# A change to a kernel

A Trainium2 kernel in raw Bass. Each change is traced through the code before it is run; then its result is given, and at the end why.

## The inputs

From the reference program:

~~~python
D_MODEL = 1024
BATCH = 1
SEQ = 512
DEPTH = 1
CHUNK = 64
N_META = 16
PAD = CHUNK - N_META
A_KDIM = 128
A_HEADS = D_MODEL // A_KDIM
A_FDIM = A_HEADS * A_KDIM
A_WIDTH = D_MODEL // 2
A_VDIM = A_WIDTH // A_HEADS
POOL_WINDOWS = (2, 4, 8, 16)
B_GROUPS = 4
B_WIDTH = D_MODEL // 2
B_GDIM = B_WIDTH // B_GROUPS
N_BRANCH = 2
SPLITS = (A_FDIM, 2 * A_FDIM, 2 * A_FDIM + A_WIDTH, 2 * A_FDIM + 2 * A_WIDTH,
          2 * A_FDIM + 2 * A_WIDTH + B_WIDTH, 2 * A_FDIM + 2 * A_WIDTH + B_WIDTH + D_MODEL)
IN_COLS = 2 * A_FDIM + 2 * A_WIDTH + B_WIDTH + N_BRANCH * D_MODEL
D_FF = ((8 * D_MODEL // 3 + 127) // 128) * 128
CONV_W = 3
EPS = 1e-6
DEPTH_2 = 2
HEAD_DIM = 64
N_Q_HEADS = 12
N_KV_HEADS_A = 4
N_MEM_HEADS = 4
N_MEM = 256
MIX_WIDTH = (N_Q_HEADS + N_MEM_HEADS) * HEAD_DIM
W_IN_A = (N_Q_HEADS + 2 * N_KV_HEADS_A + N_MEM_HEADS) * HEAD_DIM
W_IN_B = (3 * N_Q_HEADS + N_MEM_HEADS) * HEAD_DIM
WINDOW = 128
BLOCK = 128
GRID_W = 64
NA_ROWS_MAX = 8
NA_COLS = 16
def setup_inputs(seed=0):
    out = dict(first_inputs(seed))
    for name, value in second_inputs(seed + 1).items():
        if name != "x":
            out[name + "_2"] = value
    return out
def setup_inputs(seed=0):
    import zlib
    import numpy as np
    out = dict(_drawn_inputs(seed))
    spreads = {}
    factors = {'b_f': 8.0,
     'head_norm_g': 2.733,
     'conv_b': 8.0,
     'norm_mix_2': 6.479,
     'norm_ffn_2': 2.726,
     'norm_mem_2': 8.0,
     'norm_final_2': 2.875,
     'sink_a_2': 4.831}
    for name, (base, spread) in spreads.items():
        noise = np.random.default_rng([zlib.crc32(name.encode()), seed]).standard_normal(out[name].shape)
        drawn = base * np.exp(spread * noise) if base else spread * noise
        out[name] = __import__('jax').numpy.asarray(drawn.astype(out[name].dtype))
    for name, factor in factors.items():
        out[name] = (out[name] * factor).astype(out[name].dtype)
    return out
~~~

## The kernel

This version passes the check below. Parts that the changes do not touch are left out, as marked.

~~~python
from contextlib import ExitStack
import concourse.bass as bass
from concourse import mybir
from concourse.alu_op_type import AluOpType as ALU
ACT = mybir.ActivationFunctionType
AX = mybir.AxisListType
F32 = mybir.dt.float32
F32R = mybir.dt.float32r
U8 = mybir.dt.uint8
P = 128
D = 1024
KD = D // P
SEQ = 512
META = 16
T1 = META + SEQ
# ... lines 16 to 21 stand in the diff
CHUNKS = SEQ // P
PADC = 16
WINDOWS = (2, 4, 8, 16)
# ... lines 25 to 33 left out
GRID_R, GRID_C = 8, 64
BC = GRID_C // 4
# ... lines 36 to 39 left out
    at, n = {}, 0
# ... lines 41 to 43 left out
        at[name] = n
# ... lines 45 to 48 left out
    at, n = {}, 0
    for name, width in (("ident", P), ("ones", P), ("eps", 1), ("slopes", QH), ("pair_ones", P), ("restart", T1),
                        ("first_counts", 64)):
        at[name] = n
# ... lines 53 to 55 left out
def build(nc, t):
    pc, cc = columns(), constant_columns()
    ctx = ExitStack()
    with ctx:
        def sem(name):
            return ctx.enter_context(nc.semaphore(name))
        fixed = [(nc.sbuf_usable_end - nc.sbuf_bytes_remaining + 31) // 32 * 32]
        def sb(at, name, shape, dt=F32):
            size = 1 if dt == U8 else 4
            for n in shape[1:]:
                size *= n
            x = nc.alloc_sbuf_tensor_at(name, shape, dt, offset=at[0])
            at[0] += (size + 31) // 32 * 32
            return x
# ... lines 70 to 76 stand in the diff
        carrier = sb(fixed, "carrier", [P, 1])
        tiny = sb(fixed, "tiny", [P, 1])
        minus = sb(fixed, "minus", [P, 4])
        tails = [fixed[0] + 4 * SLOT * i + 4 * UNIT for i in (0, 1, 4, 5)]
        raw = [sb(fixed, f"raw{i}", [P, SLOT]) for i in range(2)]
        w_at = [fixed[0] + 4 * SLOT * i for i in range(2)]
        w_hi = [sb(fixed, f"w_hi{i}", [P, SLOT], F32R) for i in range(2)]
        w_lo = [sb(fixed, f"w_lo{i}", [P, SLOT], F32R) for i in range(2)]
        H = sb(fixed, "H", [P, KD, T1])
        z_hi = sb(fixed, "z_hi", [P, KD, T1], F32R)
        z_lo = sb(fixed, "z_lo", [P, KD, T1], F32R)
        region = fixed[0]
        at = [region]
        qf = sb(at, "qf", [P, 2 * HEADS, T1])
# ... lines 91 to 94 left out
        V = sb(at, "V", [P, CHUNKS, WIDTH])
        V0 = sb(at, "V0", [META, WIDTH])
        scratch = at[0]
        at = [first_rows]
# ... lines 99 to 104 left out
        at = [scratch]
# ... lines 106 to 110 left out
        mask_rows = nc.alloc_sbuf_tensor_at("mask_rows", [P, LEVELS * P], F32, offset=at[0])
        pool_a = sb(at, "pool_a", [P, PADC + T1])
        pool_b = sb(at, "pool_b", [P, PADC + T1])
        at = [scratch + 5 * 4 * T1]
# ... lines 115 to 117 left out
        at = [region + 2 * HEADS * 4 * T1]
        mix_hi = sb(at, "mix_hi", [P, KD, T1], F32R)
        mix_lo = sb(at, "mix_lo", [P, KD, T1], F32R)
        at = [region]
# ... lines 122 to 132 left out
        at = [k_lo_unused]
# ... lines 134 to 141 left out
        at = [scratch + 5 * 4 * T1]
# ... lines 143 to 152 left out
        at = [region]
# ... lines 154 to 167 left out
        at = [fixed[0] - 2 * 4 * KD * T1]
        ls_third = sb(at, "ls2", [P, 4, 3 * P])
        last_bias = sb(at, "bias2", [P, GRID_R * (48 + 32 + 32)])
        bias = [(first_bias, sb([(spare_bias, early_con)[l]], f"bias1_{l}", [P, GRID_R * (48 + 32 + 32)]), last_bias)
                for l in range(2)]
        pts = [sb(at, f"pts{i}", [P, 3 * P]) for i in range(2)]
        assert at[0] <= fixed[0]
        pin_hi, pin_lo = ([sb([region + slot * 4 * T1], f"pin_{kind}{g}", [P, T1], F32R) for g, slot in enumerate(slots)]
                          for kind, slots in (("hi", (1, 3, 6, 11)), ("lo", (2, 5, 7, 15))))
        at = [scratch]
        lf = sb(at, "lf", [P, T1])
        kk = sb(at, "kk", [P, T1])
# ... lines 180 to 186 stand in the diff
        sc0 = sb(at, "sc0", [META, META])
        st = sb(at, "st", [P, 4, VD])
        dec = sb(at, "dec", [P, 4])
        vh = sb(at, "vh", [P, CHUNKS, VD])
# ... lines 191 to 193 left out
        B = sb(at, "B", [P, T1])
        ps = [ctx.enter_context(nc.psum_tensor(f"ps{i}", [P, 2, 512], F32)) for i in range(4)]
        def out528(i):
            return ps[i][:, :, 0:HALF]
        def two(x):
            return x.rearrange("p (b n) -> p b n", b=2)
        ident = con[:, cc["ident"]:cc["ident"] + P]
# ... lines 201 to 205 left out
            return par[:, bass.ds(pc[name] + i, 1)]
        def halves(x, l):
            h = 2 ** l
# ... lines 209 to 216 stand in the diff
        ident_loaded, meta_loaded, par_loaded = sem("ident_loaded"), sem("meta_loaded"), sem("par_loaded")
        const_loaded, late_loaded = sem("const_loaded"), sem("late")
        w_loaded = [sem("w_loaded0"), sem("w_loaded1")]
# ... lines 220 to 224 left out
        x_copied, meta_copied = sem("x_copied"), sem("meta_copied")
        lb_step = sem("lb_step")
        def stage(prefix, *names):
# ... lines 228 to 236 stand in the diff
        class Round:
            def __init__(self, sems, base):
                self.sems, self.base = sems, base
# ... lines 240 to 243 left out
        def rounds(prefix, *counts, start={}):
            sems = stage(prefix, *counts[0])
# ... lines 246 to 262 left out
        masks_ready = sem("masks_ready")
# ... lines 264 to 271 left out
        last = stage("last", "sq", "acc", "z", "turned", "rows", "add", "sum", "root", "inv", "out_dve", "out_pool", "out_act")
# ... lines 273 to 299 left out
        def x_of(h, l):
            return X[(LEVELS * h + l) % 3]
# ... lines 302 to 379 left out
        def _(sp):
# ... lines 381 to 397 left out
            sp.dma_start(mask_rows[:, :], t["level_masks"]).then_inc(late_loaded, 16)
# ... lines 399 to 447 left out
            def bias_load(h, r):
                sp.wait_ge(*atts[1].at("bias", h - 2))
# ... lines 450 to 485 left out
            sp.wait_ge(out_sent, 16 * CHUNKS)
        @block.gpsimd
        def _(pool):
# ... lines 489 to 502 left out
            pool.wait_ge(masks_ready, 1)
# ... lines 504 to 506 left out
            for g, w in enumerate(WINDOWS):
                pool.wait_ge(ps_free[g % 2], FREED["pinog"][g % 2] + 2 + g // 2)
# ... lines 509 to 524 left out
                pool.tensor_tensor(pin[:, g, PADC:], src[:, PADC:], pin[:, g, PADC:], ALU.subtract)\
                    .then_inc(pools["ready"], 1)
                pool.wait_ge(pools["ready"], g + 1)
            def head(h):
                pool.wait_ge(mx["o"], h + 1)
# ... lines 530 to 536 stand in the diff
                pool.tensor_tensor(lo, src, hi.bitcast(F32), ALU.subtract).then_inc(done, 1)
            for p in range(3):
                pool.wait_ge(oas["hi"], p + 5)
                low(qf[:, 4 * p, :], z_hi[:, p, :], z_lo[:, p, :], oas["lo"])
# ... lines 541 to 553 left out
            for l in range(2):
# ... lines 555 to 557 left out
                def biases(h, g, r):
                    if l == 0:
                        if h >= 3:
                            pool.wait_ge(*s.at("ls", 4 * h - 8))
                        pool.tensor_tensor(bias[l][r][:, 0:3 * P], att_con[:, 0:3 * P],
                                           con[:, bass.ds(cc["slopes"] + h, 1)].to_broadcast([P, 3 * P]),
                                           ALU.mult).then_inc(s["bias"], 1)
                    else:
# ... lines 566 to 568 left out
                        for v, (first, n) in enumerate(((1, 2), (0, 3), (0, 2))):
                            x0 = first * BC
                            mask = att_con[:, 3 * P + 48 * v + x0:3 * P + 48 * v + x0 + n * BC]
# ... lines 572 to 577 left out
                        x.then_inc(s["bias"], 1)
# ... lines 579 to 591 left out
        def _(act):
# ... lines 593 to 597 left out
            act.wait_ge(n1["clear"], 1)
# ... lines 599 to 623 left out
            act.activation(z_hi[:, :, 0:META], z_meta[:, :, :], ACT.Copy).then_inc(n1["hi"], 1)
# ... lines 625 to 643 left out
            def qf_step(h):
# ... lines 645 to 649 left out
                act.activation(two(qf[:, 2 * h + 1, :]), out528(1), ACT.Sigmoid, bias=vec("b_f", h))\
# ... lines 651 to 653 left out
            def logarithms(h):
                act.wait_ge(mx["scan"], h + 1)
                act.activation(lf[:, :], qf[:, 2 * h + 1, :], ACT.Ln, scale=lbc[:, 1, h:h + 1],
                               bias=lbc[:, 0, h:h + 1]).then_inc(mx["ln"], 1)
# ... lines 658 to 664 stand in the diff
            act.activation(lbc[:, 2:4, :], lbc[:, 0:2, :], ACT.Exp).then_inc(lb_step, 1)
            split_hi(n + 2, 0)
            act.wait_ge(lb_step, 10)
# ... lines 668 to 674 left out
            act.activation(V[:, 0:2, :], ps[2][:, :, :], ACT.Copy).then_inc(vs["act"], 1)
            split_hi(n + 5, 1)
            n = UNITS["pinog"]
            with act.Fori(0, 2) as i:
                for s in range(2):
                    split_hi(n + 2 * i + s + 2, s)
# ... lines 681 to 690 stand in the diff
                act.wait_ge(mx["kd_sub"], 2 * h + 2)
                act.activation(kd[:, :], kd[:, :], ACT.Exp).then_inc(mx["kd_exp"], 1)
                expo(h, 2)
            for j in range(4):
# ... lines 695 to 699 left out
                if j >= 2:
                    act.wait_ge(ps_free[s], FREED["pinog"][s] + 4)
# ... lines 702 to 705 left out
            def head(h):
# ... lines 707 to 711 left out
                act.activation(qe[:, :], A[:, META:], ACT.Exp).then_inc(mx["qe_exp"], 1)
                act.activation(dec[:, 0:3], A[:, META + P - 1:META + 3 * P:P], ACT.Exp).then_inc(mx["qe_exp"], 1)
# ... lines 714 to 734 left out
                act.activation(kdt[0:META, 0, :], ps[2][0:META, 1, 0:P], ACT.Copy).then_inc(mx["kdt"], 1)
                act.activation(kdt[:, 1:, :], chunked(ps[2][:, 1, P:], 3), ACT.Copy).then_inc(mx["kdt"], 1)
# ... lines 737 to 743 left out
            def taken(p):
                act.wait_ge(mx["o"], 2 * p + 3)
                act.activation(qf[:, 4 * p, META:], ps[3][:, 0, :], ACT.Copy).then_inc(mx["o_read"], 1)
                act.activation(qf[:, 4 * p, 0:META], ps[3][:, 1, 96:96 + META], ACT.Copy).then_inc(mx["o_read"], 1)
            def squared(p):
                act.wait_ge(mx["o_read"], 2 * p + 3)
                act.activation(qf[:, 4 * p + 1, :], qf[:, 4 * p, :], ACT.Square).then_inc(oas["sq"], 1)
            def inverse(p, i):
# ... lines 752 to 755 left out
                act.activation(qf[:, 4 * p + 2, :], qf[:, 4 * p + 2, :], ACT.Exp, scale=-0.5).then_inc(oas["inv"], 1)
# ... lines 757 to 759 left out
            for p in range(3):
                act.wait_ge(oas["z"], p + 1)
                act.activation(z_hi[:, p, :], qf[:, 4 * p, :], ACT.Copy).then_inc(oas["hi"], 1)
# ... lines 763 to 767 left out
            act.activation(z_hi[:, 3, :], qf[:, 12, :], ACT.Copy).then_inc(oas["hi"], 1)
# ... lines 769 to 778 left out
            def residual_squares(name, tokens, sems, g=None, g2=None, order=None):
                n, freed = UNITS[name], FREED[name]
                def one(m, s, width):
                    if sems:
                        act.wait_ge(ps_free[s], freed[s] + 2 + m // 2)
                        hi, x, square = z_hi[:, m, 0:tokens], h_tile(tokens, m), sq[s][:, 0:tokens]
                        if order:
                            z, x, square = (ur, vr)[s][:, 0:tokens], natural(x), blocked(square)
                            if m >= 2:
                                act.wait_ge(*sems.at("z_lo", m - 1))
                            act.activation(blocked(z), x, ACT.Identity, scale=g(m)).then_inc(sems["z"], 1)
                            act.wait_ge(*sems.at("z", m + 1))
                            act.activation(hi, z, ACT.Copy).then_inc(sems["z_hi"], 1)
                        elif g:
                            act.activation(hi, x, ACT.Identity, scale=g(m)).then_inc(sems["z_hi"], 1)
# ... lines 794 to 823 left out
            def merged_squares():
                n, freed, sums = UNITS["down_b"], FREED["down_b"], norm_a0
                for u, (kind, m) in enumerate(MERGED):
                    act.wait_ge(used, n + u + 3)
                    split_hi(n + u + 2, (n + u) % 2, WIDTHS[n + u + 2])
                    if kind == "down":
# ... lines 830 to 832 left out
                        act.activation(z_hi[:, m, 0:SEQ], x, ACT.Identity, scale=lbc[:, 4, m:m + 1])\
                           .then_inc(sums["z_hi"], 1)
# ... lines 835 to 927 left out
            def layer(l):
                n, freed = UNITS[f"qk{l}"], FREED[f"qk{l}"]
                queries, keys, s = 6, (2, 6)[l], atts[l]
# ... lines 931 to 972 left out
                def exps(h, r, memory, blocks):
                    for b in blocks:
                        lo, width = span(memory, b)
                        act.activation(ls(r, b)[:, lo:lo + width], ls(r, b)[:, lo:lo + width], ACT.Exp,
                                       bias=neg_max[r][:, b:b + 1], accum_out=row_sum[r][:, b:b + 1])\
                           .then_inc(s["exp"], 1)
                def copy(h, memory, b):
                    _, width = span(memory, b)
# ... lines 981 to 983 left out
                def step(h, r, n_, g):
# ... lines 985 to 988 left out
                    if mid:
                        act.wait_ge(*s.at("neg", h))
                        if l == 0 and not memory:
                            act.activation(sink_exp[(r + 2) % 3][:, :], neg_max[(r + 2) % 3][:, :], ACT.Exp,
                                           bias=vec("sink", h - 1))
# ... lines 994 to 1021 left out
        def _(dve):
            def split_lo(n, s, width=UNIT):
                dve.wait_ge(hi_done, n + 1)
                dve.tensor_tensor(w_lo[s][:, 0:width], raw[s][:, 0:width], w_hi[s][:, 0:width].bitcast(F32),
                                  ALU.subtract).then_inc(lo_done, 1)
            dve.memset(stat[:, 6, 0:1], 1.0).then_inc(n1["clear"], 1)
# ... lines 1028 to 1058 left out
            dve.tensor_tensor(z_meta[:, :, :], z_meta[:, :, :],
                              par[:, pc["norm1"]:pc["norm1"] + KD].rearrange("p (k o) -> p k o", o=1)
                                 .to_broadcast([P, KD, META]), ALU.mult).then_inc(n1["meta_z"], 1)
# ... lines 1062 to 1081 left out
            dve.tensor_tensor(lbc[:, 2, :], lb0, lb1, ALU.max).then_inc(lb_step, 1)
            dve.wait_ge(lb_step, 1)
            dve.tensor_tensor(lbc[:, 0, :], lb0, lbc[:, 2, :], ALU.subtract).then_inc(lb_step, 1)
            dve.tensor_tensor(lbc[:, 1, :], lb1, lbc[:, 2, :], ALU.subtract).then_inc(lb_step, 1)
# ... lines 1086 to 1119 left out
            n = UNITS["qf"]
            with dve.Fori(0, HEADS) as h:
                split_lo(n + 2 * h + 2, 0)
                dve.wait_ge(qs["sig"], h + 1)
                dve.tensor_tensor(two(qf[:, 2 * h, :]), out528(0), two(sig[:, :]), ALU.mult).then_inc(ps_free[0], 1)
                split_lo(n + 2 * h + 3, 1)
            def scan(h):
                dve.wait_ge(mx["ln"], h + 1)
                dve.tensor_tensor_scan(A[:, :], restart, lf[:, :], 0.0, ALU.mult, ALU.add).then_inc(mx["scan"], 1)
            def keys(h):
# ... lines 1130 to 1143 stand in the diff
            dve.wait_ge(lb_step, 5)
            dve.reciprocal(lbc[:, 1, :], lbc[:, 0, :]).then_inc(lb_step, 1)
            dve.wait_ge(lb_step, 6)
            dve.tensor_tensor(lbc[:, 0, :], lbc[:, 2, :], lbc[:, 1, :], ALU.mult).then_inc(lb_step, 1)
            dve.wait_ge(lb_step, 7)
            dve.tensor_scalar(lbc[:, 1, :], lbc[:, 0, :], -1.0, 1.0, ALU.mult, ALU.add).then_inc(lb_step, 1)
            dve.tensor_scalar(lbc[:, 2, :], lbc[:, 0, :], 1.0, -1.0, ALU.mult, ALU.add).then_inc(lb_step, 1)
            dve.tensor_tensor(lbc[:, 4, :], par[:, pc["final_g"]:pc["final_g"] + KD],
                              par[:, pc["mix_g"]:pc["mix_g"] + KD], ALU.mult).then_inc(lb_step, 1)
            split_lo(n + 2, 0)
            dve.wait_ge(lb_step, 10)
            keys(0)
# ... lines 1156 to 1161 stand in the diff
            n = UNITS["pinog"]
# ... lines 1163 to 1184 stand in the diff
                dve.tensor_tensor(two(og[:, j, :]), out528(s), two(og_sigma[s][:, :]), ALU.mult)\
                   .then_inc(ps_free[s], 1)
            gated(0)
            split_lo(n + 6, 0)
# ... lines 1189 to 1194 stand in the diff
            sub(0, 1)
            key_decays()
            sub(0, 2)
# ... lines 1198 to 1201 left out
            n = UNITS["gates"]
            dve.wait_ge(masks_ready, 1)
            dve.wait_ge(ps_free[0], FREED["gates"][0] + 1)
# ... lines 1205 to 1211 stand in the diff
                def take(h, l):
                    tt = turn_of(l)
# ... lines 1214 to 1229 stand in the diff
                    sub(h, 2)
                mul_right(0)
                mul_right(1)
                if h:
                    split_lo(n + 2 * h + 1, 1)
                dve.wait_ge(mx["qe_exp"], 2 * h + 1)
# ... lines 1236 to 1244 stand in the diff
                sub(h, 3)
                mul_right(2)
                take(h, 1)
                sub(h, 4)
# ... lines 1249 to 1251 left out
                sub(h, 5)
# ... lines 1253 to 1255 left out
                if h >= 6:
                    for g in (2 * h - 12, 2 * h - 11):
                        dve.wait_ge(oas["hi"], g + 1)
                        dve.tensor_tensor(pin_lo[g][:, :], pin[:, g, PADC:], pin_hi[g][:, :].bitcast(F32),
                                          ALU.subtract).then_inc(oas["pin_lo"], 1)
                take(h, 3)
                dve.tensor_tensor(sc0[:, :], s0[:, 0:META], ident[0:META, 0:META], ALU.mult).then_inc(mx["meta"], 1)
# ... lines 1263 to 1268 left out
                dve.wait_ge(mx["qe_exp"], 2 * h + 2)
                dve.tensor_copy(st[:, 0, :], ps[2][:, 0, 0:VD]).then_inc(mx["states"], 1)
                take_meta(3)
                for c in range(1, 4):
# ... lines 1273 to 1275 left out
                    x.then_inc(mx["states"] if c < 3 else mx["score_read"], 1)
                take(h, 4)
                mul_right(6)
                if h + 1 < HEADS:
                    dve.wait_ge(mx["sub"], (h + 1) * LEVELS)
                    scan(h + 1)
                    less_decay(h + 1)
                    dve.wait_ge(mx["less"], h + 2)
# ... lines 1284 to 1317 left out
            def residual(name, tokens, sems, g=None, twice=False, order_in=None, order_out=None):
# ... lines 1319 to 1336 left out
                if sems:
                    for m in range(8):
                        s = m % 2
                        add(m, s, m // 2)
                        if g:
                            lo, hi = z_lo[:, m, 0:tokens], z_hi[:, m, 0:tokens].bitcast(F32)
                            dve.wait_ge(ps_free[s], freed[s] + 2 + m // 2)
                            dve.wait_ge(*sems.at("z_hi", m + 1))
                            if order_out:
                                dve.tensor_tensor(lo, (ur, vr)[s][:, 0:tokens], hi, ALU.subtract)\
                                   .then_inc(sems["z_lo"], 1)
                            else:
                                dve.scalar_tensor_tensor(lo, h_tile(tokens, m), g(m), hi, ALU.mult, ALU.subtract)\
                                   .then_inc(sems["z_lo"], 1)
# ... lines 1351 to 1370 left out
            def memory_split():
                for k in range(KD):
                    dve.wait_ge(mem_hi, k + 1)
                    dve.scalar_tensor_tensor(mz_lo[:, k, :], turned_memory(k), vec("mem_g", k),
                                             mz_hi[:, k, :].bitcast(F32), ALU.mult, ALU.subtract).then_inc(mem_lo, 1)
            def merged_residual():
# ... lines 1377 to 1395 left out
                for u, (kind, m) in enumerate(MERGED):
# ... lines 1397 to 1401 left out
                    if kind == "down":
                        dve.wait_ge(*s.at("z_hi", m + 1))
                        dve.wait_ge(ps_free[i], freed[i] + 2 + m // 2)
                        dve.scalar_tensor_tensor(z_lo[:, m, 0:SEQ], h_tile(SEQ, m), lbc[:, 4, m:m + 1],
                                                 z_hi[:, m, 0:SEQ].bitcast(F32), ALU.mult, ALU.subtract)\
                           .then_inc(s["z_lo"], 1)
# ... lines 1408 to 1412 left out
                    elif m % 4 == 3:
                        dve.wait_ge(used, n + u + 3)
                        l, bank = m // 4, (3, 1)[m // 4]
                        dve.tensor_copy(mv[:, 2 * l:2 * l + 2, :], ps[bank][:, :, 0:NMEM]).then_inc(mem_values, 1)
# ... lines 1417 to 1436 left out
                    dve.tensor_tensor(tile, tile, ps[1][:, half, 0:HALF_SEQ], ALU.add).then_inc(last["add"], 1)
# ... lines 1438 to 1525 left out
            def layer(l):
# ... lines 1527 to 1529 left out
                def scaled(m):
                    s_, pair = m % 2, m // 2
# ... lines 1532 to 1550 left out
                for m in range(2 * pairs):
# ... lines 1552 to 1559 left out
                    if m == 4:
                        dve.wait_ge(*s.at("mk_hi", 1))
                        dve.tensor_tensor(mk_lo[:, :, :], mk_raw[:, MH * l:MH * l + MH, :], mk_hi[:, :, :].bitcast(F32),
                                          ALU.subtract).then_inc(s["mk_lo"], 1)
# ... lines 1564 to 1592 left out
                def copy(h, memory, b):
                    _, width = span(memory, b)
# ... lines 1595 to 1604 left out
                def front_blocks(h, blocks):
                    dve.wait_ge(*s.at("bias", h + 1))
# ... lines 1607 to 1613 left out
                def step(h, r, n_, g):
# ... lines 1615 to 1618 left out
                    if front:
                        dve.wait_ge(*s.at("t", 4 * h - 8))
                        if banded:
                            dve.wait_ge(*s.at("bias", h + 1))
                        scored(h, 0)
                    if back:
                        dve.wait_ge(*s.at("exp", 4 * h - 4))
# ... lines 1626 to 1633 left out
                    if done:
                        dve.wait_ge(*s.at("inv", h - 2))
                        dve.wait_ge(*s.at("y", 4 * h - 8))
                        dve.tensor_tensor(y_slot(h - 3), chunked(y_bank(r), 4),
                                          rsum[r][:, :].rearrange("p (c o) -> p c o", o=1)
                                                       .to_broadcast([P, 4, HD]), ALU.mult).then_inc(s["out"], 1)
# ... lines 1640 to 1672 left out
                for k in range(KD):
                    dve.wait_ge(*s.at("hi", k + 1))
                    dve.tensor_tensor(mix_lo[:, k, 0:SEQ], turn_bank(k), mix_hi[:, k, 0:SEQ].bitcast(F32),
                                      ALU.subtract).then_inc(s["lo"], 1)
# ... lines 1677 to 1684 left out
        def _(pe):
# ... lines 1686 to 1701 left out
            def gemm(name, tokens, count, hi, lo, kt=KD, tile_ready=None, outs_of=None, after_unit=None, in_unit=None):
                n, freed = UNITS[name], FREED[name]
                def pair(i, tile_ready):
                    for s in range(2):
                        pe.wait_ge(ps_free[s], freed[s] + 1 + i)
                        if outs_of:
                            outs = outs_of(s)
                        else:
                            outs = outs528(s) if tokens == T1 else [(ps[s][:, 0, 0:tokens], 0, tokens)]
                        if tile_ready:
                            pe.wait_ge(lo_done, n + 2 * i + s + 3)
                            for k in range(kt):
                                if s == 0:
                                    tile_ready(k)
                                x = products(s, k, 0, hi[:, k, :], lo[:, k, :], outs, k == 0, k == kt - 1)
                                if in_unit and s == 1 and k == 3:
                                    in_unit()
                        else:
                            pe.wait_ge(hi_done, n + 2 * i + s + 1)
                            for k in range(kt):
                                rounded(s, k, 0, hi[:, k, :], lo[:, k, :], outs, k == 0)
                            pe.wait_ge(lo_done, n + 2 * i + s + 3)
                            for k in range(kt):
                                x = rest(s, k, 0, hi[:, k, :], outs, k == kt - 1)
                        x.then_inc(used, 1)
                        if after_unit and tile_ready and s == 0:
                            after_unit()
                if tile_ready:
                    pair(0, tile_ready)
                    with pe.Fori(0, count - 1) as i:
                        pair(i + 1, None)
                else:
                    with pe.Fori(0, count) as i:
                        pair(i, None)
            def late_tile(s):
                return lambda k: pe.wait_ge(*s.at("z_lo", k + 1))
# ... lines 1738 to 1797 left out
            gemm("qf", T1, HEADS, z_hi, z_lo, KD, first_tile, None, turn_two, turn_last)
# ... lines 1799 to 1803 left out
            for i in range(4):
                pe.wait_ge(lo_done, n + i + 3)
                s = i % 2
                def value_products(into):
                    for kk_ in range(2):
                        k = 2 * i + kk_
                        for zz, ww, a, b in ((z_hi, w_hi, k == 0, False), (z_lo, w_hi, False, False),
                                             (z_hi, w_lo, False, k == KD - 1)):
                            for buf, bank, lo in into:
                                x = pe.matmul(buf[:, bank, :], zz[:, k, lo:lo + P],
                                              ww[s][:, kk_ * 512:(kk_ + 1) * 512], start=a, stop=b)
                    return x
                value_products(into)
                if i == 0:
# ... lines 1818 to 1830 stand in the diff
                    if i == 0 and h:
                        pe.wait_ge(pools["free"], min(h, 6 if h < 8 else 7))
                    pe.wait_ge(lo_done, n + 2 * h + i + 3)
                for kq in (k, k + 1):
                    x = products(i, kq, 0, z_hi[:, kq, :], z_lo[:, kq, :], outs528(i), kq == 0, kq == KD - 1)
# ... lines 1836 to 1857 stand in the diff
                pe.wait_ge(mx["mul_r"], h * LEVELS + l + 1)
                pe.wait_ge(mx["exp"], h * LEVELS + l + 1)
                scores(h, turn_of(l), x_of(h, l), l)
            def decayed_keys(h):
                pe.wait_ge(mx["kd_exp"], h + 1)
                pe.wait_ge(mx["score_read"], 9 * h + 6)
                pe.transpose(ps[2][0:META, 1, 0:P], kd[:, 0:META], ident)
                for c in range(1, 4):
                    x = pe.transpose(ps[2][:, 1, c * P:(c + 1) * P], kd[:, META + (c - 1) * P:META + c * P], ident)
                x.then_inc(mx["turn"], 1)
            def states(h):
                pe.wait_ge(mx["kdt"], 2 * h + 2)
                pe.wait_ge(mx["vh"], 2 * h + 2)
                pe.wait_ge(mx["score_read"], 9 * h + 7)
                for c in range(4):
                    lhs = kdt[0:META, 0, :] if c == 0 else kdt[:, c, :]
# ... lines 1874 to 1876 left out
            def outputs(h):
                pe.wait_ge(mx["meta"], 5 * h + 5)
                pe.wait_ge(mx["score_read"], 9 * h + 11)
# ... lines 1880 to 1899 left out
            for h in range(HEADS):
# ... lines 1901 to 1908 left out
                pe.wait_ge(mx["score_read"], 9 * h + 1)
# ... lines 1910 to 1973 left out
            gemm("out", T1, 4, mix_hi, mix_lo, KD, lambda k: pe.wait_ge(brs["lo"], k + 3))
# ... lines 1975 to 2113 left out
            def layer(l):
                if l == 0:
                    def first_ready(k):
                        pe.wait_ge(*norm_a0.at("z_lo", k + 1))
# ... lines 2118 to 2127 left out
                def scores(h, r, n_, b, kv):
                    memory = n_ >= QH
                    _, width = span(memory, b)
                    bank = banks(r + b)[:, 0:width]
# ... lines 2132 to 2172 left out
                def turn(h, r, memory, b):
                    _, width = span(memory, b)
                    lo = span(memory, b)[0]
                    pe.wait_ge(*s.at("exp", 4 * h + (b + 1)))
# ... lines 2177 to 2181 left out
                def values(h, r, memory, b, kv, n_):
                    _, width = span(memory, b)
# ... lines 2184 to 2225 left out
                gemm(f"out{l}", SEQ, 4, mix_hi, mix_lo, KD, lambda k: pe.wait_ge(*s.at("lo", k + 1)))
# ... lines 2227 to 2229 left out
def constants():
    import numpy as np
    cc = constant_columns()
    c = np.zeros((P, cc["all"]), np.float32)
    c[:, cc["ident"]:cc["ident"] + P] = np.eye(P)
    c[:, cc["ones"]:cc["ones"] + P] = 1
    c[:, cc["pair_ones"]:cc["pair_ones"] + P] = np.kron(np.eye(2), np.ones((VD, VD)))
    restart = np.ones(T1)
    restart[[0] + [META + P * i for i in range(CHUNKS)]] = 0
    c[:, cc["restart"]:cc["restart"] + T1] = restart
    counts = np.array([[1 / min(i + 1, w) for i in range(16)] for w in WINDOWS])
    c[:, cc["first_counts"]:cc["first_counts"] + 64] = counts.reshape(-1)
# ... lines 2242 to 2251 stand in the diff
    a = np.zeros((P, 3 * P + 3 * 48), np.float32)
    distance = np.abs(np.arange(P)[:, None] + P - np.arange(3 * P)[None, :])
    a[:, 0:3 * P] = np.where(distance <= P, distance, -1e3 * NEG)
    x = np.arange(48)[None, :]
    for v, b in enumerate((0, 1, 3)):
        column = BC * b + np.arange(P)[:, None] % BC
        start = np.clip(column - BC // 2, 0, GRID_C - BC)
        key = BC * (b - 1) + x
        a[:, 3 * P + 48 * v:3 * P + 48 * (v + 1)] = np.where((key >= start) & (key < start + BC), 0, NEG)
# ... lines 2261 to 2305 left out
~~~

## The check

Each version is built for the chip and then run in the instruction-level simulator with its race detector on. The run must end, and the outputs must be finite and agree with the reference within bounds. A version can fail by a data race, a semaphore race, a deadlock, NaN or inf, wrong values, a read of memory that it has not written, or a refusal by the build. The simulator fills memory that was never written with NaN and refuses most reads of bytes that still belong to an earlier tile.

## Change 1, to the kernel above

~~~diff
--- before.py
+++ after.py
@@ -16,6 +16,7 @@
 HALF = T1 // 2
 EPS = 1e-6
 HEADS = D // P
+KEYS = META + SEQ // 2
 VD = 64
 WIDTH = D // 2
 LEVELS = 7
@@ -70,7 +71,7 @@
         par = sb(fixed, "par", [P, pc["all"]])
         early_con = (fixed[0] + 4 * cc["pair_ones"] + 31) // 32 * 32
         con = sb(fixed, "con", [P, cc["all"]])
-        masks = sb(fixed, "masks", [P, LEVELS, P], U8)
+        masks = sb(fixed, "masks", [P, 2, LEVELS, P // 2], U8)
         assert early_con + 4 * GRID_R * (48 + 32 + 32) <= fixed[0]
         lbc = sb(fixed, "lbc", [P, 5, KD])
         stat = sb(fixed, "stat", [P, 13, 6])
@@ -180,7 +181,7 @@
         A = sb(at, "A", [P, T1])
         qe = sb(at, "qe", [P, SEQ])
         kd = sb(at, "kd", [P, META + 3 * P])
-        X = [sb(at, f"X{i}", [P, T1]) for i in range(3)]
+        X = [sb(at, f"X{i}", [P, KEYS + HALF]) for i in range(3)]
         kdt = sb(at, "kdt", [P, 4, P])
         og_sigma = [sb([at[0] - 4 * SEQ + i * 4 * T1], f"og_sigma{i}", [P, T1]) for i in range(2)]
         sc = sb(at, "sc", [P, SEQ])
@@ -209,8 +210,21 @@
             lo = 0 if l <= 3 else META
             v = x[:, lo:T1].rearrange("p (n s h) -> p n s h", s=2, h=h)
             return v[:, :, 0, :], v[:, :, 1, :], v[:, :, 0, h - 1:h].to_broadcast([P, (T1 - lo) // (2 * h), h])
-        def right_halves(x, l):
-            return x.rearrange("p (n s h) -> p n s h", s=2, h=2 ** l)[:, :, 1, :]
+        def first_left(x, l):
+            h, lo = 2 ** l, 0 if l <= 3 else META
+            v = x[:, lo:KEYS].rearrange("p (n s h) -> p n s h", s=2, h=h)
+            return v[:, :, 0, :], v[:, :, 0, h - 1:h].to_broadcast([P, (KEYS - lo) // (2 * h), h])
+        def last_left(x, l):
+            h = 2 ** l
+            v = x[:, KEYS:T1].rearrange("p (c n s h) -> p c n s h", c=2, s=2, h=h)
+            return v[:, :, ::-1, 0, ::-1], v[:, :, ::-1, 0, h - 1:h].to_broadcast([P, 2, P // (2 * h), h])
+        def pair_right(x, l):
+            return x[:, META:KEYS].rearrange("p (c n s h) -> p c n s h", c=2, s=2, h=2 ** l)[:, :, :, 1, :]
+        def queries_of(x, l):
+            return x[:, KEYS + (0 if l <= 3 else META // 2):].rearrange("p (n h) -> p n h", h=2 ** l)
+        exchange = kdt[:, 0, :]
+        def last_keys():
+            return chunked(kk[:, KEYS:], 2)[:, :, ::-1]
         def chunked(x, n):
             return x.rearrange("p (c t) -> p c t", c=n)
         x_loaded = [sem(f"x_loaded{c}") for c in range(CHUNKS)]
@@ -228,9 +242,9 @@
             return {n: sem(f"{prefix}_{n}") for n in names}
         qs = stage("qf", "sig")
         og_sig = sem("og_sig")
-        vs = stage("v", "act", "dve")
+        vs = stage("v", "act", "dve", "exchange", "backward")
         pools = stage("pool", "step", "ready", "sum", "free")
-        mx = stage("mx", "ln", "scan", "sub", "exp", "mul_r", "mul_l", "k", "kd_sub", "kd_exp", "log_k", "less", "qe_exp",
+        mx = stage("mx", "clear", "ln", "scan", "sub", "exp", "mul_r", "mul_l", "k", "kd_sub", "kd_exp", "log_k", "less", "qe_exp",
                    "qe", "turn", "score_read", "kdt", "meta", "states", "vh", "o", "o_read")
         oas = stage("oa", "sq", "inv", "scaled", "z", "hi", "lo", "last_lo", "pin_lo", "sum")
         brs = stage("br", "sig", "a", "mixed", "hi", "lo")
@@ -530,7 +544,7 @@
                 pool.tensor_copy(vh[:, :, :], V[:, :, h * VD:(h + 1) * VD]).then_inc(mx["vh"], 1)
                 pool.tensor_copy(vh0[:, :], V0[:, h * VD:(h + 1) * VD]).then_inc(mx["vh"], 1)
             pool.wait_ge(vs["act"], 1)
-            pool.wait_ge(vs["dve"], 1)
+            pool.wait_ge(vs["dve"], 2)
             for h in range(HEADS):
                 head(h)
             def low(src, hi, lo, done):
@@ -658,7 +672,8 @@
             def log_keys(h):
                 act.wait_ge(mx["sub"], LEVELS * h)
                 act.wait_ge(mx["k"], h + 1)
-                act.activation(B[:, :], kk[:, :], ACT.Ln, bias=tiny[:, :]).then_inc(mx["log_k"], 1)
+                act.activation(B[:, 0:KEYS], kk[:, 0:KEYS], ACT.Ln, bias=tiny[:, :])
+                act.activation(chunked(B[:, KEYS:], 2), last_keys(), ACT.Ln, bias=tiny[:, :]).then_inc(mx["log_k"], 1)
             n = UNITS["v"]
             act.preload_act_table_set("natural_log_exp_and_others")
             act.wait_ge(lb_step, 3)
@@ -681,10 +696,11 @@
                     act.wait_ge(used, n + 2 * i + s + 3)
                     act.activation(two(pin[:, 2 * i + s, PADC:]), out528(s), ACT.Copy).then_inc(ps_free[s], 1)
             def expo(h, l):
-                lo = 0 if l <= 3 else META
-                x = x_of(h, l)
+                x = x_of(h, l)[:, :]
+                if l > 3:
+                    x = x[:, META // 2:].rearrange("p (b n) -> p b n", b=2)[:, :, META // 2:]
                 act.wait_ge(mx["sub"], h * LEVELS + l + 1)
-                act.activation(x[:, lo:], x[:, lo:], ACT.Exp).then_inc(mx["exp"], 1)
+                act.activation(x, x, ACT.Exp).then_inc(mx["exp"], 1)
             def first_decays(h):
                 expo(h, 0)
                 expo(h, 1)
@@ -1130,14 +1146,16 @@
                 if h:
                     dve.wait_ge(mx["turn"], 10 * (h - 1) + 2)
                     dve.wait_ge(mx["log_k"], h)
-                dve.tensor_scalar(kk[:, :], qf[:, 2 * h + 1, :], lbc[:, 2, h:h + 1], lbc[:, 1, h:h + 1],
-                                  ALU.mult, ALU.add).then_inc(mx["k"], 1)
+                dve.tensor_scalar(kk[:, 0:KEYS], qf[:, 2 * h + 1, 0:KEYS], lbc[:, 2, h:h + 1], lbc[:, 1, h:h + 1],
+                                  ALU.mult, ALU.add)
+                dve.tensor_scalar(last_keys(), chunked(qf[:, 2 * h + 1, KEYS:], 2), lbc[:, 2, h:h + 1],
+                                  lbc[:, 1, h:h + 1], ALU.mult, ALU.add).then_inc(mx["k"], 1)
             def less_decay(h):
                 dve.wait_ge(mx["scan"], h + 2)
                 dve.wait_ge(mx["log_k"], h + 1)
                 dve.tensor_tensor(B[:, :], B[:, :], A[:, :], ALU.subtract).then_inc(mx["less"], 1)
             dve.wait_ge(late_loaded, 32)
-            dve.tensor_copy(masks[:, :, :].rearrange("p a b -> p (a b)"), mask_rows[:, :]).then_inc(masks_ready, 1)
+            dve.tensor_copy(masks[:, :, :, :].rearrange("p g l b -> p (g l b)"), mask_rows[:, :]).then_inc(masks_ready, 1)
             n = UNITS["v"]
             dve.wait_ge(lb_step, 4)
             dve.tensor_tensor(lbc[:, 0, :], lbc[:, 2, :], lbc[:, 3, :], ALU.add).then_inc(lb_step, 1)
@@ -1156,6 +1174,7 @@
             split_lo(n + 3, 1)
             scan(0)
             split_lo(n + 4, 0)
+            dve.tensor_copy(exchange, ident[:, ::-1]).then_inc(vs["exchange"], 1)
             dve.wait_ge(used, n + 6)
             dve.tensor_copy(V[:, 2:4, :], ps[3][:, :, :]).then_inc(vs["dve"], 1)
             split_lo(n + 5, 1)
@@ -1163,22 +1182,26 @@
             with dve.Fori(0, 2) as i:
                 split_lo(n + 2 * i + 2, 0)
                 split_lo(n + 2 * i + 3, 1)
+            dve.wait_ge(vs["backward"], 1)
+            dve.tensor_copy(V[:, 2:4, :], ps[3][:, :, :]).then_inc(vs["dve"], 1)
             def sub(h, l):
                 x = x_of(h, l)
-                left, right, _ = halves(x[:, :], l)
                 _, aright, ref = halves(A[:, :], l)
-                bleft, _, _ = halves(B[:, :], l)
                 if l >= 3:
                     dve.wait_ge(mx["turn"], 10 * h + turn_of(l - 3) + 2)
                 elif h:
                     dve.wait_ge(mx["turn"], 10 * (h - 1) + turn_of(l + 4) + 2)
-                dve.tensor_tensor(right, aright, ref, ALU.subtract)
-                dve.tensor_tensor(left, ref, bleft, ALU.add).then_inc(mx["sub"], 1)
+                dve.tensor_tensor(queries_of(x[:, :], l), aright, ref, ALU.subtract)
+                dve.tensor_tensor(first_left(x[:, :], l)[0], first_left(A[:, :], l)[1], first_left(B[:, :], l)[0], ALU.add)
+                dve.tensor_tensor(pair_right(x[:, :], l), last_left(A[:, :], l)[1], last_left(B[:, :], l)[0], ALU.add)\
+                   .then_inc(mx["sub"], 1)
             def key_decays():
                 dve.tensor_tensor(kd[:, 0:META], A[:, META - 1:META].to_broadcast([P, META]), B[:, 0:META],
                                   ALU.add).then_inc(mx["kd_sub"], 1)
-                last = chunked(A[:, META:META + 3 * P], 3)[:, :, P - 1:P].to_broadcast([P, 3, P])
-                dve.tensor_tensor(chunked(kd[:, META:], 3), last, chunked(B[:, META:META + 3 * P], 3), ALU.add).then_inc(mx["kd_sub"], 1)
+                ends = chunked(A[:, META:KEYS], 2)[:, :, P - 1:P].to_broadcast([P, 2, P])
+                dve.tensor_tensor(chunked(kd[:, META:KEYS], 2), ends, chunked(B[:, META:KEYS], 2), ALU.add)
+                dve.tensor_tensor(kd[:, KEYS:], A[:, KEYS + P - 1:KEYS + P].to_broadcast([P, P]),
+                                  B[:, KEYS:KEYS + P][:, ::-1], ALU.add).then_inc(mx["kd_sub"], 1)
             def gated(j):
                 s = j % 2
                 dve.wait_ge(og_sig, j + 1)
@@ -1189,6 +1212,9 @@
             gated(1)
             split_lo(n + 7, 1)
             dve.wait_ge(pools["ready"], 4)
+            for x in X:
+                dve.memset(x[:, 0:META], 0.0).then_inc(mx["clear"], 1)
+            dve.wait_ge(mx["clear"], 3)
             less_decay(0)
             dve.wait_ge(mx["less"], 1)
             sub(0, 0)
@@ -1205,7 +1231,7 @@
             dve.wait_ge(ps_free[1], FREED["gates"][1] + 1)
             def head(h):
                 def mul_right(l):
-                    _, right, _ = halves(x_of(h, l)[:, :], l)
+                    right = queries_of(x_of(h, l)[:, :], l)
                     _, qright, _ = halves(qf[:, 2 * h, :], l)
                     dve.wait_ge(mx["exp"], h * LEVELS + l + 1)
                     dve.tensor_tensor(right, right, qright, ALU.mult).then_inc(mx["mul_r"], 1)
@@ -1214,16 +1240,19 @@
                     dve.wait_ge(mx["turn"], 10 * h + tt + 2)
                     dve.wait_ge(mx["score_read"], 9 * h + (l + 3 if l <= 3 else l + 4))
                     w = 2 ** l
-                    taken = sc[:, :].rearrange("p (c n s h) -> p c n s h", c=4, s=2, h=w)[:, :, :, 1, :]
-                    mask = masks[:, l, :].rearrange("p (c n s h) -> p c n s h", c=1, s=2, h=w)[:, :, :, 1, :]
-                    dve.copy_predicated(taken, mask.to_broadcast([P, 4, P // (2 * w), w]),
-                                        ps[2][:, tt % 2, 0:SEQ // 2].rearrange("p (c n h) -> p c n h", c=4, h=w))\
+                    taken = sc[:, :].rearrange("p (g c n s h) -> p g c n s h", g=2, c=2, s=2, h=w)[:, :, :, :, 1, :]
+                    mask = masks[:, :, l, :].rearrange("p g (c n h) -> p g c n h", c=1, h=w)
+                    dve.copy_predicated(taken, mask.to_broadcast([P, 2, 2, P // (2 * w), w]),
+                                        ps[2][:, tt % 2, 0:SEQ // 2].rearrange("p (c g n h) -> p g c n h", c=2, g=2, h=w))\
                        .then_inc(mx["score_read"], 1)
                 s0 = ps[3][0:META, 1, :]
                 def take_meta(l):
                     dve.wait_ge(mx["meta"], 5 * h + l + 1)
-                    dve.copy_predicated(sc0[:, :], masks[0:META, l, 0:META],
-                                        s0[:, (l + 1) * META:(l + 2) * META]).then_inc(mx["meta"], 1)
+                    w = 2 ** l
+                    dve.copy_predicated(sc0[:, :].rearrange("p (n s h) -> p n s h", s=2, h=w)[:, :, 1, :],
+                                        masks[0:META, 0, l, 0:META // 2].rearrange("p (n h) -> p n h", h=w),
+                                        s0[:, (l + 1) * META:(l + 1) * META + META // 2]
+                                        .rearrange("p (n h) -> p n h", h=w)).then_inc(mx["meta"], 1)
                 if h:
                     key_decays()
                     take(h - 1, 6)
@@ -1236,9 +1265,12 @@
                 dve.tensor_tensor(qe[:, :], qe[:, :], qf[:, 2 * h, META:], ALU.mult).then_inc(mx["qe"], 1)
                 dve.wait_ge(mx["o"], h + 1)
                 dve.wait_ge(mx["turn"], 10 * h + 2)
-                dve.tensor_tensor(chunked(sc[:, :], 4), chunked(ps[2][:, 0, :], 4),
-                                  ident.rearrange("p (c t) -> p c t", c=1).to_broadcast([P, 4, P]), ALU.mult)\
-                   .then_inc(mx["score_read"], 1)
+                for g in range(2):
+                    pair = slice(g * 2 * P, (g + 1) * 2 * P)
+                    x = dve.tensor_tensor(chunked(sc[:, pair], 2), chunked(ps[2][:, 0, pair], 2),
+                                          (ident, ident[:, ::-1])[g].rearrange("p (c t) -> p c t", c=1)
+                                          .to_broadcast([P, 2, P]), ALU.mult)
+                x.then_inc(mx["score_read"], 1)
                 take(h, 0)
                 if h + 1 < HEADS:
                     keys(h + 1)
@@ -1818,13 +1850,19 @@
                     pe.wait_ge(ps_free[1], uses[1] + 1)
                 value_products([(ps[1], 0, 0)]).then_inc(used, 1)
             uses = [uses[0], uses[1] + 1]
-            gemm("pinog", T1, 4, z_hi, z_lo)
+            def values_backward():
+                pe.wait_ge(vs["dve"], 1)
+                pe.wait_ge(vs["exchange"], 1)
+                for c in range(2):
+                    x = pe.matmul(ps[3][:, c, :], exchange, V[:, 2 + c, :], start=True, stop=True)
+                x.then_inc(vs["backward"], 1)
+            gemm("pinog", T1, 4, z_hi, z_lo, KD, lambda k: None, None, values_backward)
             uses = [uses[0] + 4, uses[1] + 4]
             n = UNITS["gates"]
             base = list(uses)
             pe.wait_ge(late_loaded, 32)
             pe.wait_ge(vs["act"], 1)
-            pe.wait_ge(vs["dve"], 1)
+            pe.wait_ge(vs["dve"], 2)
             def gate(h, i, k):
                 if k == 0:
                     pe.wait_ge(ps_free[i], base[i] + 1 + h)
@@ -1836,22 +1874,21 @@
                 if k + 2 == KD:
                     x.then_inc(used, 1)
             def scores(h, tt, x, l=None):
+                bank = ps[2][:, tt % 2, :]
                 if x is None:
-                    lhs, rhs = kk, qf[:, 2 * h, :]
+                    pe.matmul(ps[3][0:META, 1, 0:META], kk[:, 0:META], qf[:, 2 * h, 0:META], start=True, stop=True)
+                    for c in range(CHUNKS):
+                        lo = META + c * P
+                        x_ = pe.matmul(bank[:, c * P:(c + 1) * P], kk[:, lo:lo + P], qf[:, 2 * h, lo:lo + P], start=True, stop=True)
                 else:
-                    lhs, rhs = x, x[:, :]
-                bank = ps[2][:, tt % 2, :]
-                if tt <= 4:
-                    pe.matmul(ps[3][0:META, 1, tt * META:(tt + 1) * META], lhs[:, 0:META], rhs[:, 0:META],
-                              start=True, stop=True)
-                for c in range(CHUNKS):
-                    lo = META + c * P
-                    if x is None:
-                        out, queries = bank[:, c * P:(c + 1) * P], rhs[:, lo:lo + P]
-                    else:
-                        out = bank[:, c * P // 2:(c + 1) * P // 2].rearrange("p (n h) -> p n h", h=2 ** l)
-                        queries = right_halves(rhs[:, lo:lo + P], l)
-                    x_ = pe.matmul(out, lhs[:, lo:lo + P], queries, start=True, stop=True)
+                    if tt <= 4:
+                        pe.matmul(ps[3][0:META, 1, tt * META:tt * META + META // 2], x[:, 0:META],
+                                  x[:, KEYS:KEYS + META // 2], start=True, stop=True)
+                    for c in range(2):
+                        x_ = pe.matmul(bank[:, c * P:(c + 1) * P].rearrange("p (g j) -> p g j", g=2),
+                                       x[:, META + c * P:META + (c + 1) * P],
+                                       x[:, KEYS + META // 2:].rearrange("p (g c j) -> p g c j", g=2, c=2)[:, :, c, :],
+                                       start=True, stop=True)
                 x_.then_inc(mx["turn"], 1)
             def level(h, l):
                 pe.wait_ge(mx["score_read"], 9 * h + (2, 3, 4, 5, 6, 8, 9)[l])
@@ -2242,10 +2279,13 @@
     c[:, cc["eps"]] = EPS
     c[:, cc["slopes"]:cc["slopes"] + QH] = -2.0 ** (-8.0 * np.arange(1, QH + 1) / QH)
     s, q = np.arange(P)[:, None], np.arange(P)[None, :]
-    masks = np.zeros((P, LEVELS, P), np.float32)
+    masks = np.zeros((P, 2, LEVELS, P // 2), np.float32)
     for l in range(LEVELS):
         h = 2 ** l
-        masks[:, l] = (s // (2 * h) == q // (2 * h)) & (s % (2 * h) < h) & (q % (2 * h) >= h)
+        inside = (s // (2 * h) == q // (2 * h)) & (s % (2 * h) < h)
+        right = np.arange(P) % (2 * h) >= h
+        masks[:, 0, l] = inside[:, right]
+        masks[:, 1, l] = inside[::-1][:, right]
     return c, masks.reshape(P, -1)
 def attention_constants():
     import numpy as np
~~~

### Trace

**Step 1. The diff in order.**
- `KEYS = 16 + 256 = 272`.
- `masks` becomes `[P, 2, 7, 64]` U8, still 896 bytes.
- `X` becomes `[P, 536]`, 32 bytes more each; kdt and everything after it shifts 96 bytes.
- New views: `first_left`, `last_left`, `pair_right`, `queries_of`, `last_keys`. `exchange` is `kdt[:, 0, :]`.
- New semaphores `vs["exchange"]`, `vs["backward"]`, `mx["clear"]`; `vs["dve"]` now counts to 2.
- `log_keys`, `keys` and `key_decays` store the keys of chunks 2 and 3 reversed.
- `expo` covers all of X for l <= 3, and the chunk parts above that.
- The DVE writes exchange, re-copies V[:, 2:4], and memsets X's meta columns once.
- `sub`, `mul_right`, `take`, `take_meta`, the diagonal, `scores` and the mask constants are rewritten.
- The pinog gemm gains `tile_ready` and `after_unit`.

**Step 2. Is the value reversal ordered?** The DVE copies ps[3] into V[:, 2:4] (`vs["dve"]` 1) after `used` n + 6. PE runs pinog unit 0 and then `values_backward`, which waits `vs["dve"]` 1 and `vs["exchange"]` 1 and overwrites ps[3] banks 0 and 1. Both increments come earlier in the DVE's program than its pinog loop, and neither needs pinog to progress. Unit 0 needs `lo_done` n + 3, the split done as V's `split_lo(n + 4, 0)`, also earlier. The DVE then waits `backward` 1, copies, and raises `vs["dve"]` to 2; Pool's heads and PE's gates wait for 2. No cycle and no unordered overwrite appears.

The gemm passes `lambda k: None`, so pair 0 takes the `products` path and `Fori(0, 3)` runs the other three pairs. `after_unit` fires once, at s == 0.

**Step 3. Does exchange survive until it is read?** kdt shares its bytes with `og_sigma[0]`, since `at[0] - 4 * SEQ` is kdt's start. ACT writes og_sigma for the og units, units 4 to 7 of pinog; the waits of that loop are left out. `og_sigma` is computed from an og unit, and PE issues that after the exchange matmul; PE's matmuls complete in program order by the Trainium skill's TensorE page. The offsets of pool_a and pool_b are left out and cannot be compared.

**Step 4. Is the reversal consistent?** Key s = 2hn + k in a late chunk goes to column 127 − s = 2h(N − 1 − n) + h + (h − 1 − k), a right-half column. `last_left` reverses n and k, and `pair_right` writes right halves, so they agree. B is natural: `log_keys` reads `last_keys()` reversed and writes in order. Mask g = 1 uses `inside[::-1]`. The diagonal uses `ident[:, ::-1]` against reversed kk. kd's chunk 2 is reversed, and V's rows are reversed. All agree.

**Step 5. Shapes.** For l = 3, `queries_of` gives 264 / 8 = 33 groups and A's right halves give 528 / 16 = 33. For l = 6, 256 / 64 = 4 on both sides. The score bank is laid out (c g j), and `take` reads it as `(c g n h) -> g c n h`. `take_meta` takes 8 columns at (l + 1) * 16, and PE writes 8 columns at tt * 16. These match.

**Step 6. Are the new patterns legal?** `last_left` has three free dims (c, n backwards, h), within the three-pattern layout that the skill names for tensor_tensor. `take` names four free dims, g c n h. In memory the output folds to two, and the mask and PSUM source to three (g, c, 64). Whether the builder folds them is not shown, so some risk of refusal stays open.

**Step 7. Is every X column that is read also written?** Each `sub` writes META:KEYS completely: left halves by `first_left`, right halves by `pair_right`. Queries are fully written for l <= 3. For l > 3, `expo` slices to 16:272 and 280:536, both written. In the meta columns 0:16, `first_left` writes only left columns when l <= 3. The right ones hold what was there before, which explains the memset `dve.memset(x[:, 0:META], 0.0)`. It runs once, before head 0.

**Step 8. What do those meta right columns become?** `act.activation(x, x, ACT.Exp)` works in place on all 536 columns when l <= 3. Column 15 is a right column at l = 0, 1, 2 and 3 alike (15 is 1111 in binary). So `first_left` never writes it, `queries_of` starts at 272, and `pair_right` starts at 16. Is there another writer? The printed changes show none; the old `right` write into those columns was removed.

So column 15 is exponentiated in place at each visit. X is chosen by (7h + l) % 3. For buffer 0 the visits with l <= 3 are indices 0 and 3 (h = 0), 9 (h = 1), 15 (h = 2), 21 (h = 3, l = 0). The values run:
- index 0: exp(0) = 1
- index 3: 2.718
- index 9: 15.15
- index 15: about 3.8e6
- index 21: exp(3.8e6) = inf

Buffer 1 visits 1, 7, 10, 16, 22, and buffer 2 visits 2, 8, 14, 17, 23. Both overflow in head 3 too. Columns such as 7 are rewritten only on a visit with l = 3, but column 15 alone settles it.

**Step 9. Where does the inf go?** `scores` uses `x[:, 0:META]` as the stationary operand, so partition 15 of ps[3]'s meta block becomes inf, or NaN where signs or zeros mix. `take_meta` has mask 0 for row 15 at every level, so sc0 row 15 keeps its diagonal value. The outputs may therefore stay right, yet a non-finite value is produced by ACT and consumed by PE on every schedule.

**Step 10. Remaining places.** `kk` is rewritten after `turn` and `log_k` as before. `log_keys`, `keys` and `sub` each put their increment on the last of several instructions on one FIFO queue. `mx["clear"]` is waited at 3. No further fault is found.

**Step 11. Weighing.** The repeated in-place Exp of meta column 15 is certain on every schedule and reaches inf in head 3. The mask hides it from the outputs, so a pass is possible only if intermediate values are not examined. Refusal over the four free dims of `take` is a lesser possibility. The forecast is inf on the way.

Verdict before the run: it produces NaN or inf (chance of passing: 21 in 100).

### Result

The version produced NaN or inf.

~~~text
NonfiniteError: dt.float32@X0_160_set:[[536, 128], [1, 536]]_acted has 128 nonfinite elements, 0.18656716417910446%
~~~

## Trying a fix

Step 8 found it: 128 nonfinite elements of `X0`'s 128 by 536 are one column on every partition, 0.18656716417910446%, fitting column 15 under `act.activation(x, x, ACT.Exp)`. A repair must keep Exp off unrewritten meta right columns; `expo` serves all three buffers.

~~~diff
--- before.py
+++ after.py
@@ -700,5 +700,10 @@
                 if l > 3:
                     x = x[:, META // 2:].rearrange("p (b n) -> p b n", b=2)[:, :, META // 2:]
+                else:
+                    left = x[:, 0:META].rearrange("p (n s h) -> p n s h", s=2, h=2 ** l)[:, :, 0, :]
+                    x = x[:, META:]
                 act.wait_ge(mx["sub"], h * LEVELS + l + 1)
+                if l <= 3:
+                    act.activation(left, left, ACT.Exp)
                 act.activation(x, x, ACT.Exp).then_inc(mx["exp"], 1)
             def first_decays(h):
~~~

Exp now touches only columns that the same level's `sub` has just written. Column 15 keeps its zero, and the other meta right columns hold zero or an old finite left value that the mask drops. The memset stays needed, because PE still reads all 16 columns. Counts of `mx["exp"]` do not change: the increment sits on the second activation of one queue. The risk left is a wrong value or race in later heads that the inf hid. Chance of passing: 84 in 100.

The patched version passed the check.

The run confirms that with Exp kept off the meta right columns no second fault shows in the later heads; it was not run on a chip. The patch quiets the check: those columns are no longer exponentiated, and no order is added. By the code the outputs are the same without it, since the masks drop the rows that these columns feed. It gives up the single activation over all of X when l <= 3. Keeping Exp off those columns is not the only repair, though the text before the run says that a repair must: `sub` could instead rewrite the meta right columns before each Exp.

## Why change 1 failed

Exp in place grows at every visit, so over many visits it stays finite only on columns that are rewritten in between; this follows from the code's arithmetic. A function whose repeats stay bounded would not need the rewriting. Before the change `sub` wrote `right`, all the right halves of X, meta ones included, at every level up to 3.

On a chip the outputs would likely be spared (not run): column 15 as stationary operand reaches only row 15 of the meta scores, and `copy_predicated` skips that row rather than multiplying it.

On a chip. Only the checker objects to this; by the code and the pages no harm to the result on a chip follows (not run).

The trace in hindsight. The forecast was right, and Step 8 decided it; its visits and values hold on recount.

One line is false: Step 1 says that `log_keys`, `keys` and `key_decays` all store the keys of chunks 2 and 3 reversed. Only `keys` does so for both chunks. `log_keys` reads `last_keys()` and writes B in natural order, as Step 4 says, and `key_decays` reverses chunk 2 alone, since kd holds no chunk 3. The forecast does not rest on that line.

Step 6's doubt over the four free dims of `take` is settled for the build. Step 3 left pool_a and pool_b uncompared and rested on unprinted waits of the og loop; the patched version keeps those lines and passes, so the check accepts them. In the failing run the check stopped at the Exp, so Step 9's path of inf into PE was not seen; its masking of row 15 agrees with the constants. Step 11's proviso is settled: intermediate values are examined.

To carry over. When a change stops writing part of a buffer that a later in-place activation still covers, list the columns no instruction rewrites and iterate the function on them over every reuse of that buffer. A single clearing before the loop does not bound repeated Exp.
